# A change to a kernel

A Trainium2 kernel in raw Bass. Each change is traced through the code before it is run; then its result is given, and at the end why.

## The inputs

From the reference program:

~~~python
D_MODEL = 2048
BATCH = 1
SEQ = 256
DEPTH = 1
DEC_BATCH = 8
DEC_SEQ = 8
PAST_LEN = 2048
PAGE_SIZE = 128
LRU_WIDTH = D_MODEL // 2
LRU_BLOCKS = 16
LRU_BLOCK = LRU_WIDTH // LRU_BLOCKS
LRU_C = 8.0
CONV_WIDTH = 4
DN_HEAD_DIM = 128
DN_HEADS = (D_MODEL // 2) // DN_HEAD_DIM
DN_DK = DN_HEAD_DIM
DN_DV = DN_HEAD_DIM
DN_QK = DN_HEADS * DN_DK
DN_VW = DN_HEADS * DN_DV
DN_CHUNK = 64
POOL_WIDTH = D_MODEL // 2
POOL_WINDOWS = (2, 4, 8, 16)
POOL_GROUPS = 4
POOL_GROUP = POOL_WIDTH // POOL_GROUPS
POOL_BUF = 15
D_FF = 4 * D_MODEL
EPS = 1e-6
IN_SPLITS = (LRU_WIDTH, LRU_WIDTH, DN_QK, DN_QK, DN_VW, DN_VW, DN_HEADS, DN_HEADS, POOL_WIDTH, D_MODEL, D_MODEL, D_MODEL)
D_IN = sum(IN_SPLITS)
kernel_name = 'hybrid_rglru_deltanet_pool_step'
~~~

The reference program's inputs, by name, type and shape:

~~~text
x_prompt: float32 [1, 256, 2048]
x_sample: float32 [8, 8, 2048]
state_lru_h: float32 [1, 8, 1024]
state_lru_conv: float32 [1, 8, 3, 1024]
state_dn_s: float32 [1, 8, 8, 128, 128]
state_dn_conv: float32 [1, 8, 3, 3072]
state_pool: float32 [1, 8, 15, 1024]
norm_mix: float32 [1, 2048]
w_in: float32 [1, 2048, 13328]
lru_conv_w: float32 [1, 4, 1024]
lru_conv_b: float32 [1, 1024]
lru_gate_a_w: float32 [1, 16, 64, 64]
lru_gate_a_b: float32 [1, 1024]
lru_gate_x_w: float32 [1, 16, 64, 64]
lru_gate_x_b: float32 [1, 1024]
lru_lambda: float32 [1, 1024]
dn_conv_w: float32 [1, 4, 3072]
dn_a_log: float32 [1, 8]
dn_dt_bias: float32 [1, 8]
dn_norm_w: float32 [1, 128]
pool_w: float32 [1, 4, 256, 256]
pool_scale: float32 [1, 1024]
w_br_lru: float32 [1, 1024, 2048]
w_br_dn: float32 [1, 1024, 2048]
w_br_pool: float32 [1, 1024, 2048]
w_out: float32 [1, 2048, 2048]
norm_mlp: float32 [1, 2048]
w_up: float32 [1, 2048, 8192]
w_down: float32 [1, 8192, 2048]
norm_final: float32 [2048]
~~~

## The kernel

This version passes the check below. Parts that the changes do not touch are left out, as marked.

~~~python
from contextlib import ExitStack
import numpy as np
import concourse.bass as bass
from concourse import mybir
ALU = mybir.AluOpType
ACT = mybir.ActivationFunctionType
F32 = mybir.dt.float32
F32R = mybir.dt.float32r
P = 128
D = 2048
NP, DB, DT = 256, 8, 8
NS = DB * DT
N = NP + NS
# ... lines 14 to 19 left out
GROUPS, GW_ = 4, 256
EPS = 1e-6
XL0, GL0, Q0, BA0 = 0, W, 2 * W, 6 * W
Z0 = 5 * W
U0 = 6 * W + 2 * HEADS
# ... lines 25 to 30 stand in the diff
C_DNW = C_CB + 5 * KW
C_ALOG, C_DTB = C_DNW + 1, C_DNW + 2
NPAR = C_DNW + 3
RING, BANKS = 6, 4
TILE = 4 * 256
# ... lines 36 to 45 left out
class Chain:
    def __init__(self, eng, sem):
        self.eng, self.sem, self.n, self.loop = eng, sem, 0, None
    def link(self, ins):
        ins.then_inc(self.sem, 1)
        self.n += 1
        if self.loop is None:
            self.eng.wait_ge(self.sem, self.n)
        else:
            it, start, first, per = self.loop
            self.eng.wait_ge(self.sem, it * per + (self.n - first * per))
    def enter(self, it, first, per):
        assert self.loop is None
        self.loop = (it, self.n, first, per)
    def leave(self, times, name):
        _, start, _, per = self.loop
        assert self.n - start == per, (name, self.n - start)
        self.n, self.loop = start + times * per, None
def cols(t, index, width, lo=0, n=None, rows=P):
    n = width if n is None else n
    if isinstance(index, int):
        return t[0:rows, index * width + lo:index * width + lo + n]
    return t[0:rows, bass.ds(index * width + lo, n)]
def build(nc, A):
    with ExitStack() as ctx:
        place = [(nc.sbuf_base + 31) // 32 * 32]
        def sb(name, n, dt=F32):
            t = nc.alloc_sbuf_tensor_at(name, [P, n], dt, offset=place[0])
            place[0] += (4 * n + 31) // 32 * 32
            return t
        at_raw = place[0]
        RAW, HI = sb("raw", RING * TILE), sb("hi", RING * TILE, F32R)
        LO = nc.alloc_sbuf_tensor_at("lo", [P, RING * TILE], F32R, offset=at_raw)
        XH, XL = sb("x_hi", KD * N, F32R), sb("x_lo", KD * N, F32R)
        OH, OL = sb("o_hi", KW * N, F32R), sb("o_lo", KW * N, F32R)
        MG = sb("merged", KD * N)
        at_qkv = place[0]
        QKV = sb("qkv", 24 * N)
        SCR = sb("scratch", 24 * N)
        at_end = place[0]
        MH = nc.alloc_sbuf_tensor_at("merged_hi", [P, KD * N], F32R, offset=at_qkv + 4 * KD * N)
        ML = nc.alloc_sbuf_tensor_at("merged_lo", [P, KD * N], F32R, offset=at_qkv + 8 * KD * N)
        assert at_qkv + 12 * KD * N == at_end
        X2 = QKV[:, 0:KD * N]
        V0 = 16 * N
        PRM = sb("params", NPAR)
        R = sb("rms_scale", N)
        GS = sb("gate", 2 * N)
        RN, BG = sb("qk_scale_rows", N), sb("beta_gamma_rows", N)
# ... lines 95 to 102 stand in the diff
        SELW = sb("sample_tokens", P)
        BM = sb("batch_mask", DB)
        LH0, LHO = sb("lru_h0", KW * DB), sb("lru_h_out", KW * (DB + 1))
        NSP = sb("lru_rate", KW)
        RC = sb("pool_recip", GROUPS * 16)
        F16 = sb("pool_first", 32)
        SMALL = sb("small", 4)
# ... lines 110 to 112 left out
        def scr(lo, n, rows=P):
            return SCR[0:rows, lo:lo + n]
        CI, CO, PAD = scr(0, CT * 24), scr(768, CT * 27), [scr(1632, 347), scr(1984, 347)]
# ... lines 116 to 121 stand in the diff
        HR = nc.alloc_sbuf_tensor_at("head_rows", [P, 2 * N], F32R, offset=at_qkv + 4 * 24 * N)
        RM = [HR[:, 0:N], HR[:, N:2 * N]]
        WX = scr(2 * N, 4 * P, NS)
        VT, XX, YY = scr(2 * N, N), scr(3 * N, N), scr(4 * N, N)
        o = 5 * N + 64
        XT, KT, QT, KB, EG, WK1, QG1, WQS, DTM, LT, QKD = (
            scr(o, N), scr(o + N, N), scr(o + 2 * N, N), scr(o + 3 * N, N), scr(o + 4 * N, N),
            scr(o + 5 * N, P), scr(o + 5 * N + P, P), scr(o + 5 * N + 2 * P, 32 * DB), scr(o + 7 * N, N), scr(o + 8 * N, N), scr(o + 9 * N, N))
        o += 10 * N
# ... lines 131 to 136 stand in the diff
        DD = scr(2730, 2 * N)
        PW = scr(3370, GROUPS * 2 * GW_)
        PI, PO = scr(5418, KW * DB * PB), scr(6378, KW * (DB + 1) * PB)
        ZT, O1 = scr(0, 2 * N), scr(2 * N, 2 * N)
        RO = scr(4 * N, N, 16)
        ZR = nc.alloc_sbuf_tensor_at("z_rows", [P, 2 * N], F32R, offset=at_qkv + 4 * 29 * N)
        ZRM = [ZR[:, 0:N], ZR[:, N:2 * N]]
        OSQ = scr(7 * N, 8 * N)
        OV, OT = scr(7 * N, N, 16), scr(8 * N, N, 16)
        RT = [scr(15 * N, N), scr(16 * N, N)]
        HF = scr(0, 2 * N)
        T0, T1, T2 = RT[0], RT[1], scr(17 * N, N)
        SQB, TOK = QKV[:, 16 * N:18 * N], scr(18 * N, 5 * 4)
        tokens = ((P, 0), (P, P), (NS, 2 * P))
        MB = [ctx.enter_context(nc.psum_tensor(f"main{i}", [P, 512], F32)) for i in range(4)]
        AX = [ctx.enter_context(nc.psum_tensor(f"aux{i}", [P, 512], F32)) for i in range(4)]
# ... lines 153 to 169 left out
            "gw_loaded", "gates_psum", "gate_tanh", "log_a_ready", "a_ready", "one_minus_a2", "root_ready",
            "h_ready", "lho_copied", "gelu_sq", "gelu_in", "gelu_tanh"))
        of_ready, ohi_ready, o_ready = sem("of_ready"), sem("ohi_ready"), sem("o_ready")
# ... lines 173 to 182 stand in the diff
            "pool_loaded", "pool_prefix", "pool_tail", "pool_d", "pool_psum"))
        osq_ready, o_ss_psum, ro_ready, zm_ready, zb_psum, zr_tanh = map(sem, (
            "o_sq", "o_ss_psum", "o_scale_rows", "z_rows", "z_bcast", "z_tanh"))
# ... lines 186 to 195 left out
        def _(sp):
# ... lines 197 to 199 left out
            def load(n0, per, it, j, w, row, col):
# ... lines 201 to 204 left out
                rows = w[row:row + 512] if isinstance(row, int) else w[bass.ds(row, 512)]
                src = rows[:, col:col + 256] if isinstance(col, int) else rows[:, bass.ds(col, 256)]
# ... lines 207 to 252 left out
            for it in range(0, 4):
                gated(it, GPD_N, "dn")
# ... lines 255 to 269 left out
        def _(pool):
            ch = Chain(pool, pool_step)
            pool.memset(ones[:], 1.0).then_inc(ones_ready, 1)
            def select(t, pattern, base, mult, op=ALU.is_ge, fill=0.0):
                ch.link(pool.affine_select(out=t, in_=t, compare_op=op, fill=fill, base=base,
                                           pattern=pattern, channel_multiplier=mult))
            pool.memset(EONE[:], 0.0)
            pool.memset(PAD[0][:, 0:CW - 1], 0.0)
            pool.memset(PAD[1][:, 0:CW - 1], 0.0)
# ... lines 279 to 285 stand in the diff
            pool.memset(ID2[:], 0.0)
            pool.memset(SELW[:], 0.0)
            pool.memset(SEG, 1.0)
# ... lines 289 to 291 left out
            ch.link(pool.memset(F16[:], 0.0))
            pool.memset(EONE[:, 15:16], 1.0)
            ch.link(pool.memset(SELS[0:8, 0:P].bitcast(F32), 1.0))
            ch.link(pool.memset(SELS[32:40, 0:P].bitcast(F32), 1.0))
# ... lines 296 to 301 left out
            select(ident[:], [[-1, P]], 0, 1, ALU.not_equal, 1.0)
            select(SMALL[:, 1:2], [[0, 1]], -HEADS, 1)
            for c in range(2):
                select(MASKI[:, c * P:(c + 1) * P], [[1, P]], 0, -1)
            select(MASKI[:, NP:N], [[1, NS]], 0, -1)
            select(MASKI[:, NP:N], [[-DT, DB], [0, DT]], 0, 1)
            select(MASKI[:, NP:N], [[DT, DB], [0, DT]], DT - 1, -1)
            select(BM[:], [[-DT, DB]], 0, 1)
# ... lines 310 to 316 stand in the diff
                select(m, [[0, nb], [-1, 2 * s]], s - 1, 0)
            def add_squares(i):
                pool.wait_ge(sqx_ready, i + 1)
                ins = pool.tensor_tensor(QKV[:, 0:2 * N], QKV[:, 0:2 * N], QKV[:, 2 * i * N:2 * (i + 1) * N], ALU.add)
                if i == 5:
                    ins.then_inc(sqx_pool, 1)
                else:
                    ch.link(ins)
# ... lines 325 to 329 left out
            add_squares(3)
            level_mask(1)
            add_squares(4)
# ... lines 333 to 341 stand in the diff
            ch.link(pool.tensor_tensor(BM[0:NS, 0:4], BM[0:NS, 0:4], BM[0:NS, 4:8], ALU.add))
            for r in (0, 32):
                ins = pool.tensor_scalar(SELS[r:r + 16, P:2 * P], SELS[r:r + 16, 0:P].bitcast(F32), -1.0, 1.0,
                                         ALU.mult, ALU.add)
                ch.link(ins)
                ins = pool.tensor_tensor(ID2[r:r + 16, :], ident[r:r + 16, r:r + 8], ident[r:r + 16, r + 8:r + 16],
                                         ALU.add)
                if r == 0:
                    ch.link(ins)
# ... lines 351 to 353 left out
            def history(strip, strips_done, ct, evac):
                if strips_done is not None:
# ... lines 356 to 398 left out
            def head(h, following):
# ... lines 400 to 402 left out
                pool.tensor_tensor(DTM, DTM, MASKI[:], ALU.mult).then_inc(dtm_ready, 1)
                pool.wait_ge(khat_ready, h + 1)
                pool.wait_ge(vt_ready, h + 1)
                pool.tensor_tensor(QG1, QT[:, P:2 * P], EG[:, P:2 * P], ALU.mult)
                pool.tensor_tensor(samples_of(WQS, DT), samples_of(QT[:, NP:N], 0), samples_of(EG[:, NP:N], 0),
                                   ALU.mult).then_inc(qg_ready, 1)
                if following:
                    rows(h + 1).then_inc(rm_ready, 1)
                pool.wait_ge(dn_done, h + 1)
# ... lines 412 to 421 stand in the diff
            def clear_decay():
                ch.link(pool.memset(DTM, 0.0))
                pool.sem_inc(rm_ready, 1)
            def half(h0):
                ch.link(pool.memset(WQS, 0.0))
# ... lines 427 to 442 left out
            ch.link(pool.memset(ups[:, :, 0:PB], 0.0))
# ... lines 444 to 507 left out
        def qkv_steps(rms, silu, rows):
# ... lines 509 to 511 left out
            for i, part in enumerate((0, 1, 6, 2, 4, 5)):
# ... lines 513 to 517 left out
        def dn_place(k, peeled):
            if peeled:
                after = (0, 6, 11, 14, 17, 21, 24, 28, 30, 33, 35, 38, 40, 43, 45, 48, 51, 54, 59)[k]
                return 5 + after // 8, after % 8
            if k < 6:
                return ((1, 7), (2, 5), (3, 7), (4, 2), (4, 5), (4, 7))[k]
# ... lines 524 to 530 stand in the diff
            return steps
        @block.scalar
        def _(act):
            ch = Chain(act, act_step)
# ... lines 535 to 549 left out
            for g in range(4):
# ... lines 551 to 559 left out
                for i in (2 * g, 2 * g + 1):
                    act.activation(QKV[:, 2 * i * N:2 * (i + 1) * N], MG[:, 2 * i * N:2 * (i + 1) * N],
# ... lines 562 to 565 left out
            def row_scalars(part):
# ... lines 567 to 577 left out
                if part == 3:
                    act.wait_ge(row_cols, 1)
                    for c, n in enumerate((P, P, NS)):
# ... lines 581 to 589 left out
            def qk_squares(i):
# ... lines 591 to 593 left out
                for r in range(4 * i, 4 * i + 4):
                    if r >= 8:
                        act.wait_ge(sq_used, 1 + r - 7)
                    act.activation(SQ8[:, r % 8 * N:(r % 8 + 1) * N], QKV[:, r * N:(r + 1) * N],
# ... lines 598 to 648 left out
            def dn_step(h, k):
                if k == 0:
                    act.wait_ge(bc_psum, h + 1)
                    act.wait_ge(dt_ready, h + 1)
                    act.activation(DTM, DTM, ACT.Exp).then_inc(dt_exp, 1)
                    act.activation(EG, AX[2][:, 0:N], ACT.Exp)
                    act.activation(VT, cols(QKV, h, N, V0), ACT.Copy).then_inc(vt_ready, 1)
                elif k == 1:
# ... lines 657 to 666 left out
                    ins.then_inc(tok_scaled, 1)
                elif k == 15:
                    act.wait_ge(uw_psum, h + 1)
# ... lines 670 to 673 left out
                    act.activation(WK1, AX[1][:, P:2 * P], ACT.Copy, scale=-1.0).then_inc(w0_ready, 1)
                elif k == 16:
                    act.wait_ge(s1_psum, h + 1)
                    act.activation(S1, AX[2][:, 0:P], ACT.Copy).then_inc(s1_ready, 1)
            def gated(it, n0, t0, h0, after):
                if it == 0:
                    own = {8: [lambda: gate(0, 0, t0, 0)], 10: [lambda: dn_step(h0, 0)], 11: [lambda: dn_step(h0, 1)]}
                else:
                    own = joined({8: [lambda: gate(it, 0, t0, 0)]}, dn_steps(dn_step, it + h0, False))
# ... lines 683 to 699 left out
            def o_squares():
                act.wait_ge(dn_done, HEADS)
                act.activation(OSQ, QKV[:, V0:V0 + 8 * N], ACT.Square).then_inc(osq_ready, 1)
# ... lines 703 to 768 left out
        def _(dve):
            ch = Chain(dve, dve_step)
            link = ch.link
            dve.sem_inc(lo_ready, RING)
            dve.sem_inc(evacuated, BANKS)
            def tt(out, a, b, op):
                return dve.tensor_tensor(out, a, b, op)
# ... lines 776 to 780 left out
            def split(n0, per, it, j):
# ... lines 782 to 784 left out
                tt(LO[:, t], RAW[:, t], HI[:, t].bitcast(F32), ALU.subtract).then_inc(lo_ready, 1)
            def tile_done(n0, per, it, j):
                dve.wait_ge(tile_used, it * per + (n0 + j + 1 + RING))
            def rsqrt(n, ss, t0, t1, t2, out, inv_n, rows_scale=None, more=()):
# ... lines 789 to 791 left out
                dve.sem_inc(var_ready, 1)
# ... lines 793 to 806 left out
            for g in range(4):
                split(0, 8, 0, 2 * g)
                for k in range(4 * g, 4 * g + 4):
                    dve.wait_ge(xhi_ready, k + 1)
                    c = slice(k * N, (k + 1) * N)
                    stt(XL[:, c], MG[:, c], PRM[:, C_MIX + k:C_MIX + k + 1], XH[:, c].bitcast(F32),
                        ALU.mult, ALU.subtract).then_inc(xlo_ready, 1)
# ... lines 814 to 818 left out
            tt(QKV[:, 0:N], QKV[:, 0:N], QKV[:, N:2 * N], ALU.add).then_inc(sqx_sum, 1)
# ... lines 820 to 855 left out
            def silu(strip):
# ... lines 857 to 862 left out
                stt(cols(QKV, strip, 2 * N), TH, 1.0, CV, ALU.add, ALU.mult).then_inc(qkv_ready, 1)
# ... lines 864 to 867 left out
            def row_scalars(part):
# ... lines 869 to 877 left out
                elif part == 1:
# ... lines 879 to 881 left out
                    dve.sem_inc(row_c, 1)
# ... lines 883 to 888 left out
                elif part == 2:
# ... lines 890 to 899 left out
                    dve.sem_inc(row_e, 1)
# ... lines 901 to 905 left out
                elif part == 5:
# ... lines 907 to 915 left out
                    dve.sem_inc(row_g, 1)
                elif part == 3:
# ... lines 918 to 921 left out
                    dve.sem_inc(row_cols, 1)
# ... lines 923 to 927 left out
            def row_norms():
# ... lines 929 to 932 left out
                dve.sem_inc(row_beg, 1)
# ... lines 934 to 944 left out
            def lru_step(it, k):
# ... lines 946 to 955 left out
                elif k == 2:
                    dve.wait_ge(root_ready, it + 1)
                    link(stt(TI, TR, 0.5, TI, ALU.mult, ALU.mult))
                    for m in range(2):
                        first = slice(m * N + NP, (m + 1) * N, DT)
# ... lines 961 to 963 left out
                    for m in range(2):
                        first = slice(m * N + NP, (m + 1) * N, DT)
# ... lines 966 to 968 left out
                    for m in range(2):
                        c = slice(m * N, (m + 1) * N)
                        ins = dve.tensor_tensor_scan(TR[:, c], AA[:, c], TI[:, c], 0.0, ALU.mult, ALU.add)
                    ins.then_inc(h_ready, 1)
                elif k == 3:
# ... lines 974 to 976 left out
                elif k == 4:
# ... lines 978 to 980 left out
                elif k == 5:
                    dve.wait_ge(gth_ready, it + 1)
                    link(stt(GL, GQ[it], 1.0, GL, ALU.add, ALU.mult))
                elif k == 6:
                    dve.wait_ge(h_ready, it + 1)
                    stt(GL, TR, 0.5, GL, ALU.mult, ALU.mult).then_inc(of_ready, 1)
                else:
                    dve.wait_ge(ohi_ready, it + 1)
                    tt(cols(OL, it, 2 * N), GL, cols(OH, it, 2 * N).bitcast(F32), ALU.subtract).then_inc(o_ready, 1)
# ... lines 990 to 1005 left out
            def merge(n0, t0, g0, it, s, branch):
# ... lines 1007 to 1020 left out
                ins.then_inc(merged_ready, 1)
                dve.wait_ge(mhi_ready, it * 2 + (s + 1))
# ... lines 1023 to 1029 stand in the diff
                    for c, (n, lo, hi) in enumerate(((P, 0, P), (P, P, 2 * P), (NS, NP, N))):
                        ins = ts(DTM[0:n, lo:hi], AX[2][0:n, lo:hi], cols(COL, h, 1, c * 56 + 8, 1, n),
                                 ALU.subtract, 0.0, ALU.min)
                    ins.then_inc(dt_ready, 1)
                    link(tt(KT, cols(QKV, h, N, 8 * N), AX[0][:, 0:N], ALU.mult))
                    tt(QT, cols(QKV, h, N), AX[1][:, 0:N], ALU.mult)
                    tt(KB, KT, AX[3][:, 0:N], ALU.mult).then_inc(khat_ready, 1)
# ... lines 1037 to 1078 stand in the diff
                    dve.tensor_copy(WS, AX[2][:, 2 * P:3 * P]).then_inc(ws_ready, 1)
                elif k == 17:
                    dve.wait_ge(w1_psum, h + 1)
                    tt(U12[:, 0:P], U12[:, 0:P], AX[1][:, P:2 * P], ALU.add)
                    link(tt(U12[0:NS, P:2 * P], U12[0:NS, P:2 * P], AX[1][0:NS, 2 * P:3 * P], ALU.add))
                    tt(WX.rearrange("p (b v) -> p b v", b=4), U12[0:NS, None, P:2 * P].to_broadcast([NS, 4, P]),
                       BM[0:NS, 0:4, None].to_broadcast([NS, 4, P]), ALU.mult).then_inc(w_ready, 1)
                elif k == 18:
                    dve.wait_ge(fin_psum, h + 1)
                    dve.tensor_copy(cols(QKV, h, N, V0), AX[3][:, 0:N])
                    stt(S1, S1, EG[:, NP - 1:NP], AX[2][:, 0:P], ALU.mult, ALU.add)
                    for b in range(DB):
                        t = NP + DT * b + DT - 1
                        c = slice(b * P, (b + 1) * P)
                        ins = stt(SS[:, c], SS[:, c], EG[:, t:t + 1], AX[b // 4][:, b % 4 * P:(b % 4 + 1) * P],
                                  ALU.mult, ALU.add)
                    ins.then_inc(dn_done, 1)
            def gated(it, n0, t0, g0, h0, branch, after):
                gate0, merge0 = lambda: gate(n0, t0, it, 0), lambda: merge(n0, t0, g0, it, 0, branch)
# ... lines 1098 to 1104 stand in the diff
            def late(it, n0, t0, g0, h0, branch):
                gate1, merge1 = lambda: gate(n0, t0, it, 1), lambda: merge(n0, t0, g0, it, 1, branch)
                dn = [lambda k=k: dn_step(h0, k) for k in range(19)]
                if h0 is not None and it == 0:
                    return {1: [dn[7], dn[8]], 2: [dn[9], dn[10], dn[11]], 3: [dn[12], gate1, dn[13], dn[14]],
                            4: [dn[16]], 5: [dn[17], merge1, dn[18]]}
                if h0 is None:
# ... lines 1112 to 1120 left out
            def pool_sums(g):
# ... lines 1122 to 1138 left out
                link(tt(F16[:].rearrange("p (m c) -> p m c", m=2), src[:, :, PB:PB + 16],
                        RC[:, None, 16 * g:16 * (g + 1)].to_broadcast([P, 2, 16]), ALU.mult))
                for m in range(2):
                    tt(DD[:, m * N:m * N + 16], F16[:, 16 * m:16 * (m + 1)], ups[:, m, PB:PB + 16], ALU.subtract)
                    stt(DD[:, m * N + 16:m * N + NP], src[:, m, PB + 16:PB + NP], 1.0 / w,
                        ups[:, m, PB + 16:PB + NP], ALU.mult, ALU.subtract)
                    v3 = lambda t: t[:, m, PB + NP:455].rearrange("p (b t) -> p b t", b=DB)[:, :, PB:PB + DT]
                    ins = stt(DD[:, m * N + NP:(m + 1) * N].rearrange("p (b t) -> p b t", b=DB), v3(src), 1.0 / w,
                              v3(ups), ALU.mult, ALU.subtract)
                ins.then_inc(d_ready, 1)
            def pool_out(g):
# ... lines 1150 to 1155 left out
                c = slice(2 * g * N, 2 * (g + 1) * N)
                tt(OL[:, c], DD, OH[:, c].bitcast(F32), ALU.subtract).then_inc(o_ready, 1)
# ... lines 1158 to 1165 left out
            def o_norm():
# ... lines 1167 to 1170 left out
                dve.sem_inc(ro_ready, 1)
            def z_out(s):
# ... lines 1173 to 1185 left out
                tt(OL[:, c], O1, OH[:, c].bitcast(F32), ALU.subtract).then_inc(o_ready, 1)
# ... lines 1187 to 1221 left out
            def relu2(it, s):
# ... lines 1223 to 1228 left out
                tt(OL[:, c], HF, OH[:, c].bitcast(F32), ALU.subtract).then_inc(hm_ready, 1)
# ... lines 1230 to 1234 left out
            def mlp(it, after):
                own = {8 + 4 * s: [lambda s=s: relu2(it, s)] for s in range(4)}
# ... lines 1237 to 1255 left out
            dve.sem_inc(tok_var, 1)
# ... lines 1257 to 1273 left out
        def _(pe):
            pe.sem_inc(tile_used, RING)
# ... lines 1276 to 1279 left out
            def tile(n0, per, t0, tper, it, j, t, kb, blocks, xh, xl, wait=None, between=(), half=None):
                slot = (n0 + it * per + j) % RING
                pe.wait_ge(lo_ready, it * per + (n0 + j + 1 + RING))
                if wait is not None:
                    pe.wait_ge(*wait)
                for m in range(2):
                    if kb == 0:
                        pe.wait_ge(evacuated, it * tper + (t0 + t + m + 1))
                    for k in range(4):
                        at = slot * TILE + k * 256 + m * P
# ... lines 1290 to 1301 left out
            def first_tile(j):
                g, s = j // 2, j % 2
                pe.wait_ge(lo_ready, j + 1 + RING)
                for k in range(4 * g, 4 * g + 4):
                    pe.wait_ge(xlo_ready, k + 1)
                    x = slice(k * N, (k + 1) * N)
                    for m in range(2):
                        at = j % RING * TILE + k % 4 * 256 + m * P
                        ins = product(MB[2 * s + m][:, 0:N], HI[:, at:at + P], LO[:, at:at + P], XH[:, x], XL[:, x],
                                      k == 0, k == KD - 1)
                ins.then_inc(tile_used, 1)
            def x_sum():
                pe.wait_ge(sqx_sum, 1)
                pe.wait_ge(ones_ready, 1)
                pe.matmul(AX[0][:, 0:N], ones[:], QKV[:, 0:N], start=True, stop=True).then_inc(sq_used, 1)
            def beta_a(j):
                slot = (BA_N + j) % RING
                pe.wait_ge(lo_ready, BA_N + j + 1 + RING)
                for k in range(8 * j, 8 * j + 8):
                    x = slice(k * N, (k + 1) * N)
                    at = slot * TILE + k % 8 * P
                    ins = product(AX[3][:, 0:N], HI[:, at:at + P], LO[:, at:at + P], XH[:, x], XL[:, x],
# ... lines 1324 to 1334 left out
            def strip(n0, per, t0, tper, it, j, t, xh, xl, waits=None, tiles=4, between=None):
                for i in range(tiles):
                    tile(n0, per, t0, tper, it, j + i, t, 4 * i, 4 * tiles, xh, xl,
                         None if waits is None else waits(i), (between or {}).get(j + i, ()))
            def turn_rows():
                pe.wait_ge(row_g, 1)
                for c, (n, lo, hi) in enumerate(((P, 0, P), (P, P, 2 * P), (NS, NP, N))):
                    for i, row in enumerate((ROW[9], ROW[2], ROW[8])):
                        ins = pe.transpose(AX[0][0:n, c * 48 + i * 16:c * 48 + (i + 1) * 16], row[:, lo:hi],
                                           ident[0:16, 0:16])
# ... lines 1345 to 1371 left out
                ins.then_inc(gates_psum, 1)
            def lru(it, between):
                strip(LRU_N, 8, LRU_T, 4, it, 0, 0, XH, XL, between=between)
# ... lines 1375 to 1381 stand in the diff
                if k == 0:
                    pe.wait_ge(rm_ready, h + 1)
# ... lines 1384 to 1387 left out
                    lo, hi = SELS[:, 0:P], SELS[:, P:2 * P]
                    mm(AX[2][:, 0:N], hi, RM[1])
                    mm(AX[0][:, 0:N], hi, RM[0])
                    mm(AX[1][:, 0:N], lo, RM[0])
                    mm(AX[3][:, 0:N], lo, RM[1]).then_inc(bc_psum, 1)
# ... lines 1393 to 1432 stand in the diff
                    pe.wait_ge(w0_ready, h + 1)
                    pe.wait_ge(qg_ready, h + 1)
                    pe.wait_ge(ss_loaded, h * 16 + 16)
                    mm(AX[3][:, 0:P], W0, QKD[:, 0:P])
# ... lines 1437 to 1441 left out
                    mm(AX[2][:, 0:P], KDC[:, 0:P], W0).then_inc(s1_psum, 1)
                elif k == 17:
                    pe.wait_ge(s1_ready, h + 1)
                    pe.wait_ge(ws_ready, h + 1)
                    mm(AX[1][:, P:2 * P], WK1, S1)
                    mm(AX[1][:, 2 * P:3 * P], SELW[:], WS).then_inc(w1_psum, 1)
                elif k == 18:
                    pe.wait_ge(w_ready, h + 1)
                    pe.matmul(AX[3][:, P:2 * P], S1, QG1, start=True, stop=False)
                    pe.matmul(AX[3][:, P:2 * P], U12[:, 0:P], QKD[:, P:2 * P], start=False, stop=True)
                    pe.matmul(AX[3][:, NP:N], U12[:, P:2 * P], QKD[:, NP:N], start=True, stop=False)
                    pe.matmul(AX[3][:, NP:N], WS, ident.rearrange("p (b x) -> p b x", b=DB)[:, :, DT:2 * DT],
                              start=False, stop=True)
                    mm(AX[2][:, 0:P], KDC[:, P:2 * P], U12[:, 0:P])
                    for i in range(2):
                        ins = mm(AX[i][:, 0:512], KDC[32 * i:32 * (i + 1), 2 * P:3 * P], WX[32 * i:32 * (i + 1), :])
                    ins.then_inc(fin_psum, 1)
            def gated(it, n0, t0, h0, first, o0, between=None):
# ... lines 1460 to 1466 stand in the diff
                                between[j] = list(between.get(j, ())) + [(b, lambda h=h, k=k: dn_step(h, k, first))]
                for s in range(2):
                    strip(n0, 12, t0, 8, it, 6 * s, 4 * s, XH, XL, between=between)
                    strip(n0, 12, t0, 8, it, 6 * s + 4, 4 * s + 2, OH, OL,
                          waits=(lambda i: (o_ready, o0 + 2 * (i + 1))) if first is not None and s == 0 else None,
# ... lines 1472 to 1475 left out
            def pool_product(g):
# ... lines 1477 to 1482 left out
                for m in range(2):
                    for k in range(2):
                        at = (2 * g + k) * GW_ + m * P
                        ins = pe.matmul(AX[m][:, 0:N], PW[:, at:at + P], DD[:, k * N:(k + 1) * N],
# ... lines 1487 to 1601 left out
~~~

## The check

Each version is built for the chip and then run in the instruction-level simulator with its race detector on. The run must end, and the outputs must be finite and agree with the reference within bounds. A version can fail by a data race, a semaphore race, a deadlock, NaN or inf, wrong values, a read of memory that it has not written, or a refusal by the build. The simulator fills memory that was never written with NaN and refuses most reads of bytes that still belong to an earlier tile. The race detector takes semaphore waits and drains, with what follows from them, as order. Queue order serves between TensorE's matmuls and transposes, except in the row-tile case below; on another engine it does not order a compute instruction's write after an earlier compute instruction's read, whatever the distance. It also counts as data races, when nothing orders them, two engines on one PSUM bank and 32-partition quadrant, reads included; two matmuls from different row tiles of one tiling mode into one bank and quadrant; and two Pool instructions in which different Q7 cores both read or both write the same 16 partitions, the cores being counted from each operand's start partition. A wait on an engine's compute instruction covers its earlier compute instructions. Most reads of SBUF or PSUM bytes last written under another tensor's name are refused, padding included.

## Change 1, to the kernel above

~~~diff
--- before.py
+++ after.py
@@ -25,6 +25,7 @@
 G0 = {"lru": U0 + W, "dn": U0 + W + D, "pool": U0 + W + 2 * D}
 BACK = {"lru": D, "dn": D + W, "pool": D + 2 * W}
 CT = 32
+CB, SMALL_LEVELS = 32, 4
 C_MIX, C_MLP, C_FIN, C_CW = 0, KD, 2 * KD, 3 * KD
 C_CB = C_CW + CT * CW
 C_GA, C_GX, C_LAM, C_PS = C_CB + KW, C_CB + 2 * KW, C_CB + 3 * KW, C_CB + 4 * KW
@@ -95,8 +96,8 @@
         RS, SELS = sb("rows_split", 2 * N, F32R), sb("row_pickers", 2 * P, F32R)
         COL = sb("token_columns", 3 * 56)
         MASKI = sb("mask_incl", N)
-        LM = sb("level_masks", 6 * P)
-        M1T = sb("mask_first_t", P)
+        LM = sb("level_masks", 2 * P)
+        CM = sb("block_masks", 6 * CB)
         ident, ones = sb("ident", P), sb("ones", P)
         EONE = sb("one_column", 32)
         ID2 = sb("ident_pairs", 8)
@@ -116,6 +117,7 @@
         CV, TR, TI, TH, G2, GL, AA = (scr(2336 + 2 * N * i, 2 * N) for i in range(7))
         GWT = scr(2336 + 14 * N, 4 * P)
         SEG = scr(2336 + 14 * N + 4 * P, N, 16)
+        FM = QKV[:, 18 * N:18 * N + 6 * P]
         ROW = [SCR[0:16, 2976 + N * i:2976 + N * (i + 1)] for i in (0, 1, 2, 3, 6, 7, 8, 9, 10, 11)]
         SQ8, SQA = MG[:, 0:8 * N], MG[:, 0:2 * N]
         GQ = (G2, G2, G2, MG[:, 14 * N:16 * N])
@@ -131,6 +133,8 @@
         VB, KBG, KDC = scr(o, 3 * P), scr(o + 3 * P, 3 * P), scr(o + 6 * P, 3 * P)
         W0, U12, S1, WS = scr(o + 9 * P, P), scr(o + 10 * P, 2 * P), scr(o + 12 * P, P), scr(o + 13 * P, P)
         SS = scr(o + 14 * P, DB * P)
+        QKS = scr(2 * N + 3 * N + 64 + 2 * N, 2 * N).rearrange("p (g n) -> p g n", g=2)[:, :, NP:N]
+        XTC, XXC, YYC = W0[:, 0:3 * CB], U12[:, 0:3 * CB], YY[:, 0:3 * CB]
         assert o + 22 * P == 24 * N
         UP = scr(0, 910)
         SA, SB_ = scr(910, 910), scr(1820, 910)
@@ -173,10 +177,10 @@
         gate_ready, merged_ready, mhi_ready, mlo_ready = map(sem, (
             "gate_ready", "merged_ready", "merged_hi_ready", "merged_lo_ready"))
         (rm_ready, bc_psum, dt_ready, dt_exp, dtm_ready, qg_ready, khat_ready, vt_ready, tok_psum, tok_scaled,
-         lt_ready, xt_psum, x_ready, y_psum, y_ready, z_psum, uw_psum, w0_ready, s1_psum, s1_ready, ws_ready,
+         x_cleared, x_ready, y_psum, y_ready, z_psum, uw_psum, w0_ready, s1_psum, s1_ready, ws_ready,
          w1_psum, w_ready, fin_psum, dn_done, ss_loaded, ss_stored) = map(sem, (
             "dn_rows", "dn_bcast_psum", "dn_decay_in", "dn_decay_exp", "dn_decay_masked", "dn_qg", "dn_khat",
-            "dn_v_copied", "dn_tok_psum", "dn_tok_scaled", "dn_lt", "dn_xt_psum", "dn_x", "dn_y_psum", "dn_y",
+            "dn_v_copied", "dn_tok_psum", "dn_tok_scaled", "dn_x_cleared", "dn_x", "dn_y_psum", "dn_y",
             "dn_z_psum", "dn_uw_psum", "dn_w0", "dn_s1_psum", "dn_s1", "dn_ws", "dn_w1_psum", "dn_w", "dn_fin_psum",
             "dn_done", "dn_state_loaded", "dn_state_stored"))
         pool_loaded, pfx_ready, ptail_copied, d_ready, py_psum = map(sem, (
@@ -279,7 +283,7 @@
             pool.memset(ident[:], 0.0)
             pool.memset(MASKI[:], 1.0)
             pool.memset(LM[:], 1.0)
-            pool.memset(M1T[:], 1.0)
+            pool.memset(FM[:, 0:5 * P], 1.0)
             pool.memset(BM[:], 1.0)
             pool.memset(RS[:].bitcast(F32), 0.0)
             pool.memset(SELS[:].bitcast(F32), 0.0)
@@ -310,7 +314,8 @@
             select(BM[:], [[DT, DB]], DT - 1, -1)
             def level_mask(level):
                 s = 2 << level
-                m = LM[:, level * P:(level + 1) * P]
+                m = FM[:, (level + 1) * P:(level + 2) * P] if level < SMALL_LEVELS else \
+                    LM[:, (level - SMALL_LEVELS) * P:(level - SMALL_LEVELS + 1) * P]
                 nb = P // (2 * s)
                 select(m, [[-2 * s, nb], [0, 2 * s]], -s, 1)
                 select(m, [[2 * s, nb], [0, 2 * s]], 2 * s - 1, -1)
@@ -333,9 +338,13 @@
             add_squares(5)
             for level in range(2, 6):
                 level_mask(level)
-            select(M1T[:], [[-2, P // 2], [0, 2]], 0, 1)
-            select(M1T[:], [[2, P // 2], [0, 2]], 0, -1)
-            select(M1T[:], [[0, P // 2], [1, 2]], -1, 0)
+            select(FM[:, 0:P], [[-2, P // 2], [0, 2]], 0, 1)
+            select(FM[:, 0:P], [[2, P // 2], [0, 2]], 0, -1)
+            select(FM[:, 0:P], [[0, P // 2], [1, 2]], -1, 0)
+            ch.link(pool.tensor_copy(FM[:, 5 * P:6 * P], ident[:]))
+            fm = FM.rearrange("p (m j c) -> p m j c", m=6, j=4)
+            ch.link(pool.tensor_tensor(fm[:, :, 0:2, :], fm[:, :, 0:2, :], fm[:, :, 2:4, :], ALU.add))
+            ch.link(pool.tensor_tensor(CM.rearrange("p (m c) -> p m c", m=6), fm[:, :, 0, :], fm[:, :, 1, :], ALU.add))
             ch.link(pool.tensor_scalar(SMALL[:, 2:3], SMALL[:, 1:2], -1.0, 1.0, ALU.mult, ALU.add))
             ch.link(pool.tensor_copy(SELW[:, 0:NS].rearrange("p (b t) -> p b t", b=DB),
                                      ident.rearrange("p (b x) -> p b x", b=DB)[:, :, 0:DT]))
@@ -412,10 +421,15 @@
                 pool.dma_start(A["s_out"][:, h].rearrange("b k v -> k b v"),
                                SS.rearrange("p (b v) -> p b v", b=DB)).then_inc(ss_stored, 16)
                 pool.dma_start(A["p_out"][h], S1).then_inc(ss_stored, 16)
+                if following:
+                    pool.memset(XT[:, 0:NP], 0.0)
+                    pool.memset(XX[:, 0:NP], 0.0).then_inc(x_cleared, 1)
                 pool.wait_ge(ss_stored, h * 32 + 32)
             def clear_rows():
-                for t in (XT, LT, XX, YY, QKD):
-                    pool.memset(t[NS:P, NP:N], 0.0)
+                pool.memset(XT, 0.0)
+                ch.link(pool.memset(XX[:, 0:NP], 0.0))
+                pool.sem_inc(x_cleared, 1)
+                pool.memset(QKD[NS:P, NP:N], 0.0)
                 for t in (VB, KBG):
                     pool.memset(t[NS:P, 2 * P:3 * P], 0.0)
                 ch.link(pool.memset(U12[NS:P, P:2 * P], 0.0))
@@ -524,7 +538,7 @@
             return (5 + (k - 6) // 2, (3, 7)[k % 2]) if k < 18 else (11, 6)
         def dn_steps(step, h, late):
             steps = {}
-            for k in range(19):
+            for k in (0, 1, *range(3, 19)):
                 pos = dn_place(k, False)[0] + 4
                 if (pos > 12) == late:
                     steps.setdefault(pos - 12 * late, []).append(lambda k=k: step(h, k))
@@ -1023,7 +1037,22 @@
                 stt(cols(ML, it, 4 * N, 2 * s * N, 2 * N), sums, 0.5,
                     cols(MH, it, 4 * N, 2 * s * N, 2 * N).bitcast(F32), ALU.mult, ALU.subtract) \
                     .then_inc(mlo_ready, 1)
-            both = ((P, slice(0, NP), True), (NS, slice(NP, N), False))
+            both = ((P, slice(0, NP)), (NS, slice(NP, N)))
+            def beside(t, i, j):
+                return t[CB * i:CB * (i + 1), 0:NP].rearrange("p (u x) -> p u x", u=2)[:, :, CB * j:CB * (j + 1)]
+            def diagonal(t, i, units=None):
+                if units == 2 or i >= 2:
+                    return beside(t, i, i)
+                wide = t[CB * i:CB * (i + 1), CB * i:CB * i + 2 * P]
+                tail = t[CB * i:CB * (i + 1), CB * i:CB * i + 2 * P + CB]
+                return bass.AP(tail.tensor, tail.offset, [list(tail.ap[0]), [P, 3], [1, CB]])
+            def blocks(t, i):
+                n = 3 if i < 2 else 2
+                return t[CB * i:CB * (i + 1), 0:n * CB].rearrange("p (u c) -> p u c", u=n)
+            def mask(m, i=None):
+                if i is None:
+                    return CM[:, None, m * CB:(m + 1) * CB].to_broadcast([P, 2, CB])
+                return CM[CB * i:CB * (i + 1), None, m * CB:(m + 1) * CB].to_broadcast([CB, 3 if i < 2 else 2, CB])
             def dn_step(h, k):
                 if k == 0:
                     dve.wait_ge(bc_psum, h + 1)
@@ -1037,42 +1066,65 @@
                 elif k == 1:
                     dve.wait_ge(tok_psum, h + 1)
                     dve.wait_ge(dtm_ready, h + 1)
-                    for n, c, _ in both:
-                        ins = tt(LT[0:n, c], AX[0][0:n, c], DTM[0:n, c], ALU.mult)
+                    tt(LT[:, 0:NP], AX[0][:, 0:NP], DTM[:, 0:NP], ALU.mult)
+                    link(tt(LT[0:NS, NP:N], AX[1][0:NS, N:N + NS], DTM[0:NS, NP:N], ALU.mult))
+                    for i in range(4):
+                        ins = tt(blocks(YYC, i), diagonal(LT, i), mask(0, i), ALU.mult)
                     link(ins)
-                    m = M1T[:, None, :].to_broadcast([P, 2, P])
-                    tt(YY[:, 0:NP].rearrange("p (c i) -> p c i", c=2), LT[:, 0:NP].rearrange("p (c i) -> p c i", c=2),
-                       m, ALU.mult)
-                    link(tt(YY[0:NS, NP:N], LT[0:NS, NP:N], M1T[0:NS, 0:NS], ALU.mult))
-                    idb = ident[:, None, :].to_broadcast([P, 2, P])
-                    tt(XT[:, 0:NP].rearrange("p (c i) -> p c i", c=2), idb,
-                       YY[:, 0:NP].rearrange("p (c i) -> p c i", c=2), ALU.subtract)
-                    tt(XT[0:NS, NP:N], ident[0:NS, 0:NS], YY[0:NS, NP:N], ALU.subtract).then_inc(lt_ready, 1)
-                    for n, c, _ in both:
+                    tt(XTC[:, 0:2 * CB].rearrange("p (u c) -> p u c", u=2), mask(5),
+                       YYC[:, 0:2 * CB].rearrange("p (u c) -> p u c", u=2), ALU.subtract)
+                    link(tt(XTC[0:NS, 2 * CB:3 * CB], CM[0:NS, 5 * CB:6 * CB], YYC[0:NS, 2 * CB:3 * CB], ALU.subtract))
+                    dve.transpose(XXC[:, 0:2 * CB], XTC[:, 0:2 * CB])
+                    dve.transpose(XXC[0:NS, 2 * CB:3 * CB], XTC[0:NS, 2 * CB:3 * CB]).then_inc(x_ready, 1)
+                    for n, c in both:
                         tt(QKD[0:n, c], AX[1][0:n, c], DTM[0:n, c], ALU.mult)
-                elif k == 2:
-                    dve.wait_ge(xt_psum, h + 1)
-                    dve.tensor_copy(XX[:, 0:NP], AX[0][:, 0:NP])
-                    dve.tensor_copy(XX[0:NS, NP:N], AX[0][0:NS, NP:N]).then_inc(x_ready, 1)
                 elif k < 15 and k % 2:
                     level = (k - 3) // 2
                     dve.wait_ge(y_psum, h * 6 + (level + 1))
-                    m = LM[:, level * P:(level + 1) * P]
-                    ins = tt(YY[:, 0:NP].rearrange("p (c i) -> p c i", c=2),
-                             AX[1][:, 0:NP].rearrange("p (c i) -> p c i", c=2),
-                             m[:, None, :].to_broadcast([P, 2, P]), ALU.mult)
-                    if level < 2:
-                        ins = tt(YY[0:NS, NP:N], AX[1][0:NS, NP:N], m[0:NS, 0:NS], ALU.mult)
+                    if level < SMALL_LEVELS:
+                        ins = tt(YYC[:, 0:2 * CB].rearrange("p (u c) -> p u c", u=2),
+                                 AX[0][:, 0:2 * CB].rearrange("p (u c) -> p u c", u=2), mask(level + 1), ALU.mult)
+                        if level < 2:
+                            ins = tt(YYC[0:NS, 2 * CB:3 * CB], AX[0][0:NS, 2 * CB:3 * CB],
+                                     CM[0:NS, (level + 1) * CB:(level + 2) * CB], ALU.mult)
+                    else:
+                        m = LM[:, (level - SMALL_LEVELS) * P:(level - SMALL_LEVELS + 1) * P]
+                        ins = tt(YY[:, 0:NP].rearrange("p (c i) -> p c i", c=2),
+                                 AX[1][:, 0:NP].rearrange("p (c i) -> p c i", c=2),
+                                 m[:, None, :].to_broadcast([P, 2, P]), ALU.mult)
                     ins.then_inc(y_ready, 1)
                 elif k < 15:
                     level = (k - 4) // 2
                     dve.wait_ge(z_psum, h * 6 + (level + 1))
-                    for n, c, prompt in both:
-                        if prompt or level < 2:
-                            if level < 5:
-                                tt(XX[0:n, c], XX[0:n, c], AX[2][0:n, c], ALU.subtract)
-                            ins = tt(XT[0:n, c], XT[0:n, c], AX[3][0:n, c], ALU.subtract)
-                    ins.then_inc(x_ready, 1)
+                    if level < SMALL_LEVELS - 1:
+                        ins = tt(XTC[:, 0:2 * CB], XTC[:, 0:2 * CB], AX[0][:, P:P + 2 * CB], ALU.subtract)
+                        c = slice(2 * CB, 3 * CB)
+                        if level == 0:
+                            ins = tt(XTC[0:NS, c], XTC[0:NS, c], AX[0][0:NS, P + 2 * CB:P + 3 * CB], ALU.subtract)
+                        link(ins)
+                        ins = dve.transpose(XXC[:, 0:2 * CB], XTC[:, 0:2 * CB])
+                        if level == 0:
+                            ins = dve.transpose(XXC[0:NS, c], XTC[0:NS, c])
+                        ins.then_inc(x_ready, 1)
+                        if level == 1:
+                            for i in range(2):
+                                r = slice(CB * i, CB * (i + 1))
+                                tt(XT[r, NP + CB * i:NP + CB * (i + 1)], XTC[r, c], AX[0][r, P + 2 * CB:P + 3 * CB],
+                                   ALU.subtract)
+                    elif level == SMALL_LEVELS - 1:
+                        for i in range(4):
+                            r = slice(CB * i, CB * (i + 1))
+                            ins = tt(diagonal(XT, i, 2), XTC[r, 0:2 * CB].rearrange("p (u c) -> p u c", u=2),
+                                     AX[0][r, P:P + 2 * CB].rearrange("p (u c) -> p u c", u=2), ALU.subtract)
+                        link(ins)
+                        for i in range(4):
+                            ins = dve.transpose(diagonal(XX, i, 2), diagonal(XT, i, 2))
+                        ins.then_inc(x_ready, 1)
+                    else:
+                        if level < 5:
+                            tt(XX[:, 0:NP], XX[:, 0:NP], AX[2][:, 0:NP], ALU.subtract)
+                        ins = tt(XT[:, 0:NP], XT[:, 0:NP], AX[3][:, 0:NP], ALU.subtract)
+                        ins.then_inc(x_ready, 1)
                 elif k == 16:
                     dve.wait_ge(s1_psum, h + 1)
                     dve.wait_ge(s1_ready, h + 1)
@@ -1098,7 +1150,7 @@
                 dn = [lambda k=k: dn_step(h0, k) for k in range(19)]
                 own = {8: [gate0], 10: [merge0]}
                 if h0 is not None and it == 0:
-                    own = {8: [gate0], 9: [dn[0]], 10: [dn[1], dn[2]], 11: [dn[3], merge0, dn[4]], 12: [dn[5], dn[6]]}
+                    own = {8: [gate0], 9: [dn[0]], 10: [dn[1]], 11: [dn[3], merge0, dn[4]], 12: [dn[5], dn[6]]}
                 elif h0 is not None:
                     own = joined(own, dn_steps(dn_step, it + h0, False))
                 walk(split, n0, 12, it, 12, joined(after, own))
@@ -1375,7 +1427,12 @@
                 strip(LRU_N, 8, LRU_T, 4, it, 4, 2, XH, XL, between=between)
             for it in range(4):
                 lru(it, {7: [(7, lambda: gates(it))]})
-            units = ((P, 0, P), (P, P, 2 * P), (NS, NP, N))
+            wide_x, wide_k, wide_v = (scr(lo, 3 * P) for lo in (5 * N + 64, 6 * N + 64, 2 * N))
+            def tiles32(level):
+                for u in range(3 if level < 2 else 2):
+                    for i in range(4 if u < 2 else 2):
+                        yield (u, i, slice(CB * i, CB * (i + 1)), slice(CB * u, CB * (u + 1)),
+                               slice(u * P + CB * i, u * P + CB * (i + 1)))
             def dn_step(h, k, first):
                 def mm(out, a, b):
                     return pe.matmul(out, a, b, start=True, stop=True)
@@ -1393,40 +1450,44 @@
                 elif k == 1:
                     pe.wait_ge(khat_ready, h + 1)
                     pe.wait_ge(vt_ready, h + 1)
-                    for n, lo, hi in units:
-                        mm(AX[0][0:n, lo:hi], KT[:, lo:hi], KB[:, lo:hi])
-                        mm(AX[1][0:n, lo:hi], KT[:, lo:hi], QT[:, lo:hi])
-                    for c, (n, lo, hi) in enumerate(units):
-                        pe.transpose(AX[2][0:n, c * P:(c + 1) * P], VT[:, lo:hi], ident[:])
-                        ins = pe.transpose(AX[3][0:n, c * P:(c + 1) * P], KT[:, lo:hi], ident[:])
+                    pe.wait_ge(x_cleared, h + 1)
+                    for lo in (0, P):
+                        mm(AX[0][:, lo:lo + P], KT[:, lo:lo + P], KB[:, lo:lo + P])
+                        mm(AX[1][:, lo:lo + P], KT[:, lo:lo + P], QT[:, lo:lo + P])
+                    mm(AX[1][:, NP:NP + P].rearrange("p (g n) -> p g n", g=2), wide_k[:, NP:NP + P], QKS)
+                    for c in range(3):
+                        pe.transpose(AX[2][:, c * P:(c + 1) * P], wide_v[:, c * P:(c + 1) * P], ident[:])
+                        ins = pe.transpose(AX[3][:, c * P:(c + 1) * P], wide_k[:, c * P:(c + 1) * P], ident[:])
                     ins.then_inc(tok_psum, 1)
-                elif k == 2:
-                    pe.wait_ge(lt_ready, h + 1)
-                    for n, lo, hi in units[0:2]:
-                        pe.transpose(AX[0][:, lo:hi], XT[:, lo:hi], ident[:])
-                    mm(AX[0][0:NS, NP:N], XT[:, NP:N], ident[:, 0:NS]).then_inc(xt_psum, 1)
                 elif k < 15 and k % 2:
                     level = (k - 3) // 2
                     pe.wait_ge(x_ready, h * 7 + (level + 1))
-                    for n, lo, hi in units[:3 if level < 2 else 2]:
-                        ins = mm(AX[1][0:n, lo:hi], LT[:, lo:hi], XX[:, lo:hi])
+                    if level < SMALL_LEVELS:
+                        for u, i, r, c, at in tiles32(level):
+                            ins = mm(AX[0][r, c], LT[r, at], XXC[r, c])
+                    else:
+                        if level == SMALL_LEVELS:
+                            pe.wait_ge(tok_scaled, h + 1)
+                        for lo in (0, P):
+                            ins = mm(AX[1][:, lo:lo + P], LT[:, lo:lo + P], XX[:, lo:lo + P])
                     ins.then_inc(y_psum, 1)
                 elif k < 15:
                     level = (k - 4) // 2
                     pe.wait_ge(y_ready, h * 6 + (level + 1))
-                    if level == 0:
-                        pe.wait_ge(tok_scaled, h + 1)
-                    for n, lo, hi in units[:3 if level < 2 else 2]:
-                        if level < 5:
-                            mm(AX[2][0:n, lo:hi], XT[:, lo:hi], YY[:, lo:hi])
-                        ins = mm(AX[3][0:n, lo:hi], YY[:, lo:hi], XT[:, lo:hi])
+                    if level < SMALL_LEVELS:
+                        for u, i, r, c, at in tiles32(level):
+                            ins = mm(AX[0][r, P + CB * u:P + CB * (u + 1)], YYC[r, c], XTC[r, c])
+                    else:
+                        for lo in (0, P):
+                            if level < 5:
+                                mm(AX[2][:, lo:lo + P], XT[:, lo:lo + P], YY[:, lo:lo + P])
+                            ins = mm(AX[3][:, lo:lo + P], YY[:, lo:lo + P], XT[:, lo:lo + P])
                     ins.then_inc(z_psum, 1)
                 elif k == 15:
                     pe.wait_ge(x_ready, h * 7 + 7)
-                    for c, (n, lo, hi) in enumerate(units):
-                        mm(AX[0][0:n, c * P:(c + 1) * P], XT[:, lo:hi], VB[:, c * P:(c + 1) * P])
-                    for c in (1, 2):
-                        n, lo, hi = units[c]
+                    for c in range(3):
+                        mm(AX[0][:, c * P:(c + 1) * P], wide_x[:, c * P:(c + 1) * P], VB[:, c * P:(c + 1) * P])
+                    for c, lo, hi in ((1, P, 2 * P), (2, NP, N)):
                         ins = mm(AX[1][:, lo:hi], KBG[:, c * P:(c + 1) * P], XT[:, lo:hi])
                     ins.then_inc(uw_psum, 1)
                 elif k == 16:
@@ -1460,7 +1521,7 @@
                 between = dict(between or {})
                 if h0 is not None:
                     for h in (h0, it + h0) if it == 1 else (it + h0,):
-                        for k in range(19):
+                        for k in (0, 1, *range(3, 19)):
                             j, b = dn_place(k, h == h0)
                             j -= 12 * (it + h0 - h)
                             if 0 <= j < 12:
~~~

### Trace

1. The hunks, in order.
- Constants `CB, SMALL_LEVELS = 32, 4`.
- `LM` shrinks from 6P to 2P, `M1T` goes, and `CM` of 6·32 columns arrives.
- `FM` is QKV columns 18N to 18N+6P.
- `QKS` is a two-group view over QT and KB. `XTC` lies in W0, `XXC` in U12 and `YYC` in YY, 96 columns each.
- Semaphores: `lt_ready` and `xt_psum` go, `x_cleared` arrives.
- Pool: masks are built in FM and folded to CM. XT and XX are cleared at setup and after each head with a following head.
- Step 2 leaves the step lists of DVE, ACT and PE.
- DVE: helpers `diagonal`, `blocks`, `mask`, and new bodies for k=1 and for the solve levels.
- PE: full-width products in k=1 and k=15, 32x32 products into AX[0] for levels 0 to 3, and AX[1], AX[2], AX[3] for levels 4 and 5.

2. Masks. FM occupies QKV columns 5760 to 6528, inside 24N = 7680. `add_squares` printed for i up to 5 reaches column 12N, and the ACT squares reach 16N, so neither touches FM. `pool.memset(FM[:, 0:5 * P], 1.0)` plus the linked `tensor_copy` of `ident` fill all six. For s up to 16 the block width 2s is at most 32, so on partition p only j = p//32 holds nonzeros; two folds collect them in CM. LM is indexed 0 and 1 for levels 4 and 5. The later overwrite of FM by the QKV strips depends on left-out lines.

3. Are the k=1 wide products backed by written bytes? `QKS` starts at 5N+64+2N, which is QT; its second group is KB, columns 256 to 319 of each. The output AX[1] 256:384 holds K·Q, then K·KB, and LT reads `AX[1][0:NS, N:N + NS]`, columns 320 to 383. That matches. `wide_k` runs 64 columns into QT, complete at `khat_ready`. `wide_v` runs 64 columns into XX, zeroed by Pool and covered by `pe.wait_ge(x_cleared, h + 1)`. `wide_x` at k=15 runs into KT, also written. All are under the name `scratch`.

4. Does `x_cleared` keep count? Setup gives 1 through `sem_inc` after a link; head h with a following head gives h+2. PE for head h+1 waits for h+2. Pool clears after `dn_done` for h+1, which follows `fin_psum` and so PE's reads of XT. Equal.

5. Operands on DVE. `diagonal(LT, 1)` builds [32, 3, 32] with step 128 starting at column 32, ending at column 320, the end of LT. `mask(0, i)` starts on partition 32i, as LT does, so both SBUF inputs share a quadrant. Transposes act on 32x32 blocks, and `XXC` is the blockwise transpose of `XTC`. No illegal operand shows.

6. Row tiles on PE. `mm(AX[0][r, c], LT[r, at], XXC[r, c])` uses row tile i and column tile i. Among these 32x32 products only row tile i reaches quadrant i of AX[0], so the different-row-tile collision the Trainium skill's PSUM page describes does not arise among them. Each product starts and stops alone, so clearing the written-bits costs nothing.

7. Counts of `x_ready` per head: k=1 gives 1, levels 0 to 5 give 2 to 7. PE at level L waits for h·7+L+1, and k=15 for h·7+7. `y_ready` and `z_psum` give six each. Counts agree.

8. Bank ownership of AX[0], level 0, h=0. PE writes y in columns 0 to 95 after `x_ready` 1. DVE's preceding reads of AX[0], for LT, come before that increment; its trailing QKD reads are in AX[1], which PE next writes at level 4. PE writes z in columns 128 to 223 after `y_ready` 1. DVE subtracts all of z before the linked point and then transposes with the increment to 2. Clean.

9. Level 1, k=6, h=0. DVE waits `z_psum` 2. It subtracts z for columns 0:64 of XTC and links, then issues `ins = dve.transpose(XXC[:, 0:2 * CB], XTC[:, 0:2 * CB])` and `ins.then_inc(x_ready, 1)`, which makes 3. Only afterwards come the two instructions `tt(XT[r, NP + CB * i:...], XTC[r, c], AX[0][r, P + 2 * CB:P + 3 * CB], ALU.subtract)`, reading AX[0] in quadrants 0 and 1. What does PE do at `x_ready` 3? At k=7, level 2, it has `pe.wait_ge(x_ready, h * 7 + (level + 1))`, that is 3, and then writes `AX[0][r, c]` in all four quadrants. The bytes differ (columns 0 to 63 against 192 to 223), but bank and quadrant are the same.

10. Could another PE wait cover those two reads? In the peeled placement k=6 has after = 24 and k=7 has 28, both in tile 8, blocks 0 and 4. In the other placement they are (5, 3) and (5, 7), both in tile 5. In the printed part of `tile`, waits on `lo_ready` stand at the tile's head and on `evacuated` before each m when kb is 0. The peeled k=6 sits in DVE's walk slot 12, ahead of later splits only, so tile 8's `lo_ready` was met earlier. Tile 8 is a kb = 0 tile of the OH strip, but its `evacuated` wait concerns main-bank evacuations, not this step. For heads in the later placement, tile 5 has kb = 4 and no such wait. The semaphore increment on the transpose covers DVE instructions before it, not the two after. Nothing printed orders them.

11. Level 2 and after. Level 2 subtracts and transposes before incrementing, and level 3 reads AX[0] before its linked point. Levels 4 and 5 read AX[2] and AX[3] before the increment. The level-1 tail writes XT, which PE reads at k=15, covered by later `x_ready` values. Only the AX[0] bank is exposed.

12. Reuse of W0 and U12. ACT writes W0 at k=15 after `uw_psum`, which follows PE's level-3 reads. XXC occupies U12 columns 0 to 95, apart from the cleared half at 128 to 255. YY at level 4 is written after `y_psum`, behind the level-3 z products. No failure there.

13. Weighing. Shapes, counts and values hold, and no build refusal appears. The one fault is step 9: two DVE reads of AX[0] follow the increment that releases PE's next writes to the same bank and quadrants. It recurs for every head. Values would stay right, since the columns differ, so the race detector meets it as a PSUM bank conflict. The forecast is a data race.

Verdict before the run: it fails with a data race (chance of passing: 5 in 100).

### Result

The version failed with a data race.

~~~text
PsumBankConflict: PSUM bank conflict (core 0): PE WRITE(aux0) and the earlier DVE READ(aux0) both use PSUM bank 4, partitions 0-31, and nothing orders them: the earlier instruction is DVE instruction #619 and engine PE is only synchronized with DVE instructions through #618.
Prior Instruction I-5070 : DVE TensorTensor out=[dt.float32@scratch_58_set+1920:[[7680, 32], [1, 32]]] in=[dt.float32@scratch_58_set+6080:[[7680, 32], [1, 32]], dt.float32@aux0_set+192:[[512, 32], [1, 32]]] op=AluOpType.subtract 
Current Instruction I-10018 :  PE Matmult wait:S[dn_x]>=3 out=[dt.float32@aux0_set:[[512, 32], [1, 32]]] in=[dt.float32@scratch_58_set+6144:[[7680, 32], [1, 32]], dt.float32@scratch_58_set+4224:[[7680, 32], [1, 32]]] start_tensor_calc=True stop_tensor_calc=True tile_size=(32, 32) tile_position=(0, 0) 
~~~

## Trying a fix

Step 9 found this: DVE #619, the `scratch` +1920 subtract reading `aux0` +192, follows the `x_ready` transpose #618, and PE's level-2 product waits only for `dn_x` 3. Both subtracts must precede the increment; moving them ahead of the transpose keeps every count unchanged.

~~~diff
--- before.py
+++ after.py
@@ -1103,8 +1103,4 @@
                             ins = tt(XTC[0:NS, c], XTC[0:NS, c], AX[0][0:NS, P + 2 * CB:P + 3 * CB], ALU.subtract)
                         link(ins)
-                        ins = dve.transpose(XXC[:, 0:2 * CB], XTC[:, 0:2 * CB])
-                        if level == 0:
-                            ins = dve.transpose(XXC[0:NS, c], XTC[0:NS, c])
-                        ins.then_inc(x_ready, 1)
                         if level == 1:
                             for i in range(2):
@@ -1112,4 +1108,8 @@
                                 tt(XT[r, NP + CB * i:NP + CB * (i + 1)], XTC[r, c], AX[0][r, P + 2 * CB:P + 3 * CB],
                                    ALU.subtract)
+                        ins = dve.transpose(XXC[:, 0:2 * CB], XTC[:, 0:2 * CB])
+                        if level == 0:
+                            ins = dve.transpose(XXC[0:NS, c], XTC[0:NS, c])
+                        ins.then_inc(x_ready, 1)
                     elif level == SMALL_LEVELS - 1:
                         for i in range(4):
~~~

The increment on the transpose now covers both reads of AX[0], so PE's wait for 3 orders its level-2 writes after them. The subtracts read XTC columns finished at level 0 and write XT columns that no level before k=15 reads. No count or space changes. The remaining risk is a fault in later levels or heads that the first stop hid; the printed waits show none. Chance of passing: 84 in 100.

The patched version passed the check.

The run confirms that with both reads ahead of the increment the check finds no conflict in any head, and that no other fault that the check can find was hidden; the patched version was not run on a chip. The patch cures the fault. It gives up the possible overlap of the two subtractions with PE's level-2 products, since `x_ready` now comes after them, and adds no link. The other printed levels read their PSUM results before the increment.

## Why change 1 failed

The rule, from the PSUM page of the Trainium skill, is that two engines must be ordered by bank and quadrant, not by bytes. Before the change, every subtraction from `AX[2]` and `AX[3]` stood ahead of `ins.then_inc(x_ready, 1)`. By that page the chip does not arbitrate: overlapping accesses raise `PSUM_COLLISION` and colliding reads mostly return wrong data, here into `XT` for the sample tokens. Whether they overlap in time was not run.

The trace in hindsight. Step 9 decided it. Step 10 is false at "Tile 8 is a kb = 0 tile of the OH strip": `strip(n0, 12, t0, 8, it, 6 * s, 4 * s, XH, XL, between=between)` with s = 1 spans tiles 6 to 9 of XH, so tile 8 has kb = 8 and no `evacuated` wait, which only strengthens the finding. Step 13 is false for a chip at "Values would stay right, since the columns differ": the PSUM page has colliding reads mostly returning wrong data.

The overwrite of FM in step 2, DVE's walk order in step 10 and ACT's write of W0 in step 12 rest on left-out lines. The failing run settles that no other wait covered the read; the pass of the patched version supports steps 2 to 8, 11 and 12 for the check.

To carry over. When a PSUM result is evacuated in several instructions and one carries the increment that releases the next matmul, check that every read of that bank and quadrant stands at or before the increment, or is ordered against that matmul by another wait, even where the matmul writes other columns.
